# A change to a kernel

A Trainium2 kernel in raw Bass. Each change is traced through the code before it is run; then its result is given, and at the end why.

## The inputs

From the reference program:

~~~python
D_MODEL = 1024
BATCH = 1
SEQ = 128
DEPTH = 1
DEC_BATCH = 1
DEC_SEQ = 512
PAST_LEN = 128
GRID_W = 64
CHUNK = GRID_W
N_HEADS = 4
HEAD_DIM = 256
D_MLSTM = N_HEADS * HEAD_DIM
N_FGROUPS = 4
FGROUP_DIM = 128
D_FOURIER = N_FGROUPS * FGROUP_DIM
N_EXPERTS = 16
N_EGROUPS = 4
EXPERTS_PER_GROUP = N_EXPERTS // N_EGROUPS
TOP_K = 2
D_EXPERT = 512
ALPHA = (2 * DEPTH) ** 0.25
BETA = (8 * DEPTH) ** -0.25
LN_EPS = 1e-6
SPLIT_POINTS = (D_MLSTM, 2 * D_MLSTM, 3 * D_MLSTM, 4 * D_MLSTM, 4 * D_MLSTM + D_FOURIER,
                4 * D_MLSTM + D_FOURIER + D_MODEL, 4 * D_MLSTM + D_FOURIER + 2 * D_MODEL)
GATE_OFFSET = 4 * D_MLSTM + D_FOURIER + 2 * D_MODEL
N_IN = GATE_OFFSET + 4 * N_HEADS
kernel_name = "mlstm_fnet_gated_moe_diffusion_step"
_drawn_inputs = setup_inputs
def setup_inputs(seed: int = 0) -> dict:
    key = jax.random.key(seed)
    ks = jax.random.split(key, 26)
    nrm = lambda k, shape, s: jax.random.normal(k, shape, jnp.float32) * s
    b_in = nrm(ks[8], (DEPTH, N_IN), 0.02)
    f_bias = jax.random.uniform(ks[9], (DEPTH, 2 * N_HEADS), jnp.float32, 3.0, 6.0)
    b_in = b_in.at[:, GATE_OFFSET + 2 * N_HEADS:].add(f_bias)
    return {
        "x_prompt": nrm(ks[0], (BATCH, SEQ, D_MODEL), 1.0),
        "x_sample": nrm(ks[1], (DEC_BATCH, DEC_SEQ, D_MODEL), 1.0),
        "state_C": nrm(ks[2], (DEC_BATCH, DEPTH, 2, N_HEADS, HEAD_DIM, HEAD_DIM), 0.1),
        "state_n": nrm(ks[3], (DEC_BATCH, DEPTH, 2, N_HEADS, HEAD_DIM), 0.1),
        "state_m": nrm(ks[4], (DEC_BATCH, DEPTH, 2, N_HEADS), 1.0),
        "c": nrm(ks[5], (DEC_BATCH, D_MODEL), 1.0),
        "c_ctx": nrm(ks[6], (D_MODEL,), 1.0),
        "w_in": nrm(ks[7], (DEPTH, D_MODEL, N_IN), D_MODEL ** -0.5),
        "b_in": b_in,
        "w_a": nrm(ks[10], (DEPTH, D_MLSTM, D_MODEL), D_MLSTM ** -0.5),
        "w_b": nrm(ks[11], (DEPTH, D_FOURIER, D_MODEL), D_FOURIER ** -0.5),
        "w_out": nrm(ks[12], (DEPTH, D_MODEL, D_MODEL), BETA * D_MODEL ** -0.5),
        "g_head": 1.0 + nrm(ks[13], (DEPTH, D_MLSTM), 0.02),
        "ln1_g": 1.0 + nrm(ks[14], (DEPTH, D_MODEL), 0.02),
        "ln1_b": nrm(ks[15], (DEPTH, D_MODEL), 0.02),
        "ln2_g": 1.0 + nrm(ks[16], (DEPTH, D_MODEL), 0.02),
        "ln2_b": nrm(ks[17], (DEPTH, D_MODEL), 0.02),
        "w_ada": nrm(ks[18], (DEPTH, D_MODEL, 6 * D_MODEL), 0.5 * D_MODEL ** -0.5),
        "b_ada": nrm(ks[19], (DEPTH, 6 * D_MODEL), 0.02),
        "w_router": nrm(ks[20], (D_MODEL, N_EXPERTS), D_MODEL ** -0.5),
        "b_router": nrm(ks[21], (N_EXPERTS,), 0.01),
        "w_gate": nrm(ks[22], (DEPTH, N_EXPERTS, D_MODEL, D_EXPERT), D_MODEL ** -0.5),
        "w_up": nrm(ks[23], (DEPTH, N_EXPERTS, D_MODEL, D_EXPERT), D_MODEL ** -0.5),
        "w_down": nrm(ks[24], (DEPTH, N_EXPERTS, D_EXPERT, D_MODEL), BETA * D_EXPERT ** -0.5),
    }
def setup_inputs(seed=0):
    import zlib
    import numpy as np
    out = dict(_drawn_inputs(seed))
    spreads = {}
    factors = {'state_C': 8.0,
     'state_n': 8.0,
     'state_m': 8.0,
     'g_head': 46.721,
     'ln2_g': 23.254,
     'ln2_b': 23.386,
     'b_router': 19.143}
    for name, (base, spread) in spreads.items():
        noise = np.random.default_rng([zlib.crc32(name.encode()), seed]).standard_normal(out[name].shape)
        drawn = base * np.exp(spread * noise) if base else spread * noise
        out[name] = __import__('jax').numpy.asarray(drawn.astype(out[name].dtype))
    for name, factor in factors.items():
        out[name] = (out[name] * factor).astype(out[name].dtype)
    return out
~~~

## The kernel

This version passes the check below. Parts that the changes do not touch are left out, as marked.

~~~python
from contextlib import ExitStack
import numpy as np
import concourse.bass as bass
from concourse import mybir
F32 = mybir.dt.float32
F32R = mybir.dt.float32r
I32 = mybir.dt.int32
ALU = mybir.AluOpType
ACT = mybir.ActivationFunctionType
AX = mybir.AxisListType.X
P = 128
D = 1024
# ... lines 13 to 15 left out
NT = T // P
NL = TL // P
H, HD = 4, 256
NZ = 52
# ... lines 20 to 22 left out
E, EG, EPG = 16, 4, 4
DE = 512
SLOT_TILES = (2 * T + E * (P - 1)) // P
ROW_TILES = SLOT_TILES + 1
MAX_TILES = NT
ALPHA = 2.0 ** 0.25
# ... lines 29 to 31 left out
N_ADA = 6 * D // 512
FIRST_ADA = (0, 2)
LATE_ADA = N_ADA - 4
N_ZB = NZ // 4
# ... lines 36 to 44 left out
def build(nc, a):
    ctx = ExitStack()
    with ctx:
        def sb(name, shape, dt=F32):
            return ctx.enter_context(nc.sbuf_tensor(name, shape, dt))
        def pb(name):
            return ctx.enter_context(nc.psum_tensor(name, [P, 512], F32))
        def sem(name):
            return ctx.enter_context(nc.semaphore(name))
# ... lines 54 to 67 stand in the diff
        hT_hi = at("hT_hi", [P, KT, T], R1_AT)
        hT_lo = at("hT_lo", [P, KT, T], R3_AT)
        w_hl = at("w_hl", [P, 2, 2, KT, P], R2_AT)
        raw = [r2[:, 4096 + s * 2048:4096 + (s + 1) * 2048].rearrange("p (k n) -> p k n", k=KT) for s in range(2)]
        stack = zf[0:92, 0:P]
        wgate_raw = zf[:, 128:256].rearrange("p (k n) -> p k n", k=KT)
        wgate = zf[:, 256:1280].rearrange("p (k n) -> p k n", k=KT)
        xT = zf[:, 2048:7168].rearrange("p (k t) -> p k t", k=KT)
        h_tmp = [zf[:, 7168 + s * T:7168 + (s + 1) * T] for s in range(2)]
        wgate_hl = at("wgate_hl", [P, 2, KT, P], Z_AT + 4 * 8448)
        ada_first = [w.rearrange("p (k n) -> p k n", k=KT) for w in (r1[:, 0:4096], r3[:, 0:4096])]
        ada_end = [w.rearrange("p (k n) -> p k n", k=KT) for w in (r2[:, 0:2048], r2[:, 2048:4096], zf[:, 15872:17920], zf[:, 17920:19968])]
# ... lines 80 to 86 stand in the diff
        c0T = zf[:, ZV * T:ZV * T + 8 * 2 * 257].rearrange("p (j b v) -> p j b v", j=8, b=2)
        dp = [r2[:, s * 2048:(s + 1) * 2048].rearrange("p (s t) -> p s t", s=NL) for s in range(2)]
        qs = [r2[:, 4096 + s * 1024:4096 + (s + 1) * 1024].rearrange("p (b t) -> p b t", b=2) for s in range(2)]
        md = r2[:, 6144:6656]
        wq = r2[:, 6656:7168]
        ktok = r2[:, 2048:3072]
        n_out = [r2[0:2, 7168 + s * 512:7680 + s * 512] for s in range(2)]
# ... lines 94 to 122 left out
        xr = r3[:, :].rearrange("p (t d) -> p t d", t=NT)
        rows1 = r2[:, :].rearrange("p (r d) -> p r d", r=8)
        LN_SEEN, FIN_SEEN = 2, 2 + NT
        ROW_TILE = (NL, NL, None, None, 0, 0, 1, 1, 2, 2, 3, 3)
        G1L, G1C, S2L, S2C, H2L, H2C, LN1G, LN1B = range(8)
        h2 = r1[:, 0:5120].rearrange("p (t d) -> p t d", t=NT)
        h2T = [zf[:, 16384 + s * 1024:16384 + (s + 1) * 1024].rearrange("p (k t) -> p k t", k=KT) for s in range(2)]
        prob = r2[:, 0:80].rearrange("p (t e) -> p t e", t=NT)
        rt = r2[:, 80:560].rearrange("p (n t e) -> p n t e", n=6, t=NT)
# ... lines 132 to 137 stand in the diff
        in_tile_r = at("in_tile_r", [P, 2 * NT, ROW_TILES], R2_AT + 4 * 3328)
        chosen_r = at("chosen_r", [P, NT * E], R2_AT + 4 * 480)
        before_r = at("before_r", [P, P], Z_AT + 4 * 23552)
        ones_r = at("ones_r", [P, P], Z_AT + 4 * 23680)
        tile_f, row_f = r2[:, 3600:3610], r2[:, 3616:3626]
        NC = P + 2 * ROW_TILES + 2 * NT
        const_i = zf[:, 22528:22528 + NC].bitcast(I32)
# ... lines 145 to 151 left out
        hg = zf[:, 22528:23552]
# ... lines 153 to 167 left out
        before = sb("before", [P, P])
# ... lines 169 to 186 left out
        fin_mean, fin_sq, alpha_rstd = (late[:, 30 + NT * n:30 + NT * n + NT] for n in range(3))
        slot_i = late[:, 45:55].bitcast(I32)
        slot_tok = late[:, 56:56 + ROW_TILES].bitcast(I32)
# ... lines 190 to 194 left out
        mv = sb("mv", [P, 20, 2])
        rstd = sb("rstd", [P, 20])
# ... lines 197 to 204 left out
        bank = [pb(f"bank{n}") for n in range(8)]
# ... lines 206 to 218 left out
        ada_dve = sem("ada_dve")
# ... lines 220 to 223 left out
        h_hi = sem("h_hi")
        cols_ready = sem("cols_ready")
# ... lines 226 to 232 stand in the diff
        hT_ready = sem("hT_ready")
        wgate_ready = sem("wgate_ready")
# ... lines 235 to 240 left out
        dve_chain = sem("dve_chain")
        pool_chain = sem("pool_chain")
# ... lines 243 to 289 left out
        merged_lo_done = sem("merged_lo_done")
        y_mm = sem("y_mm")
# ... lines 292 to 302 stand in the diff
        logits_mm = sem("logits_mm")
        soft_in = sem("soft_in")
# ... lines 305 to 314 left out
        hg_full = sem("hg_full")
        cell_ready = sem("cell_ready")
        waited = sem("waited")
# ... lines 318 to 348 left out
        def _(sp):
# ... lines 350 to 354 left out
            def load_raw(src, blk, s):
                sp.dma_start(raw[s].rearrange("p k n -> p (k n)"), src[bass.ds(blk, 1)].rearrange("b p n -> (b p) n")).then_inc(raw_full[s], 16)
            def load_late(m, s):
                sp.dma_start(ada_ring[s].rearrange("p k n -> p (k n)"), a["w_ada_blocks"][bass.ds(m + 4, 1)].rearrange("b p n -> (b p) n")).then_inc(ada_full[s], 16)
# ... lines 359 to 373 left out
            def load_raws(i, late):
                for s in range(2):
                    sp.wait_ge(w_lo, 4 * i + 2 * s - 2)
                    load_raw(a["w_in_blocks"], 2 * i + s, s)
                    if late:
                        sp.wait_ge(ada_dve, 32 * i + 16 * s + 16)
# ... lines 380 to 390 stand in the diff
                         zeros[:, :].unsqueeze(1).to_broadcast([P, (SLOT_TILES - E) * KT, P])).then_inc(y_stored, 16)
            sp.wait_ge(rows_turned, 12)
# ... lines 393 to 419 left out
            sp.dma_start(xr[:, 0:NL, :].rearrange("p t d -> p (t d)"), a["x_rows"][:, 0:NL * D]).then_inc(x_loaded, 16)
            sp.wait_ge(y_mm, KT)
            sp.dma_start(wo_raw[1].rearrange("p k n -> p (k n)"), a["w_out_halves"][1]).then_inc(wo_loaded, 16)
            sp.wait_ge(mod_stored, 16)
            for r, src in ((G1L, mod_d[0, 2 * D:3 * D]), (G1C, mod_d[1, 2 * D:3 * D])):
                sp.dma_start(rows1[:, r, :], src.partition_broadcast(P)).then_inc(x_loaded, 16)
            sp.wait_ge(y_gated, KT)
            sp.dma_start(xr[:, NL, :], a["x_rows"][:, NL * D:NT * D]).then_inc(x_loaded, 16)
            for s, rows in enumerate((((S2L, mod_d[0, 4 * D:5 * D]), (H2L, mod_d[0, 3 * D:4 * D]), (LN1G, a["ln1_g"][0, :]), (LN1B, a["ln1_b"][0, :])),
                                      ((S2C, mod_d[1, 4 * D:5 * D]), (H2C, mod_d[1, 3 * D:4 * D])))):
                for r, src in rows:
                    sp.dma_start(rows1[:, r, :], src.partition_broadcast(P)).then_inc(rows1_loaded[s], 16)
            def load_gate_up(e, which=(0, 1)):
                for w, name, full, lo in [((g_raw, "w_gate_rows", wg_full, g_lo), (u_raw, "w_up_rows", wu_full, u_lo))[n] for n in which]:
                    if not (isinstance(e, int) and e == 0):
                        sp.wait_ge(lo, 2 * e)
                    sp.dma_start(w, a[name][bass.ds(e, 1)].rearrange("e p n -> (e p) n")).then_inc(full, 16)
            def load_down(e):
                if not (isinstance(e, int) and e == 0):
                    sp.wait_ge(d_lo, 2 * e)
                sp.dma_start(d_raw, a["w_down_rows"][bass.ds(e, 1)].rearrange("e p n -> (e p) n")).then_inc(wd_full, 16)
# ... lines 441 to 467 left out
        def _(pool):
            chain = [0]
            def then(ins):
                chain[0] += 1
                ins.then_inc(pool_chain, 1)
                pool.wait_ge(pool_chain, chain[0])
# ... lines 474 to 504 left out
            nc.gpsimd.memset(row_keep[:, :], 1.0).then_inc(pool_chain, 1)
            nc.gpsimd.memset(neg_keep[:, :], -1.0).then_inc(pool_chain, 1)
            chain[0] += 2
            pool.wait_ge(pool_chain, chain[0])
            for g in range(2):
                nc.gpsimd.memset(row_keep[64 * g:64 * g + 1, :], 0.0).then_inc(pool_setup, 1)
                nc.gpsimd.memset(neg_keep[64 * g:64 * g + 1, :], 0.0).then_inc(pool_setup, 1)
            pool.wait_ge(hT_ready, KT)
# ... lines 513 to 519 stand in the diff
                nc.gpsimd.dma_start(a["new_m"][0, 0, 0, :].rearrange("(h o) -> h o", o=1), bm_row[0:4, T - 1:T]).then_inc(small_stored, 16)
                nc.gpsimd.dma_start(a["new_m"][0, 0, 1, :].rearrange("(h o) -> h o", o=1), bm_row[32:36, TL:TL + 1]).then_inc(small_stored, 16)
            for m in range(KT):
                pool.wait_ge(y_gated, m + 1)
                nc.gpsimd.tensor_tensor(z[:, ZGA + m, :], z[:, ZGA + m, :], z[:, ZGB + m, :], ALU.add).then_inc(merged, 1)
            pool.wait_ge(y_mm, KT)
            nc.gpsimd.iota(const_i[:, 0:P], pattern=[[1, P]], base=-P, channel_multiplier=0).then_inc(pool_chain, 1)
            nc.gpsimd.iota(const_i[:, P:P + ROW_TILES], pattern=[[P, ROW_TILES]], base=0, channel_multiplier=0).then_inc(pool_chain, 1)
            nc.gpsimd.iota(const_i[:, P + ROW_TILES:P + 2 * ROW_TILES], pattern=[[1, ROW_TILES]], base=1, channel_multiplier=0).then_inc(pool_chain, 1)
            nc.gpsimd.iota(const_i[:, P + 2 * ROW_TILES:NC], pattern=[[0, 2], [P, NT]], base=0, channel_multiplier=1).then_inc(pool_chain, 1)
# ... lines 530 to 545 stand in the diff
                    pool.wait_ge(hg_turned, j)
                    gather(j)
            pool.wait_ge(y_stored, 16 * last_one + 48)
            pool.sem_inc(waited, 1)
            for tt in range(NT):
                for k in range(2):
                    nc.gpsimd.indirect_dma_start(yg[tt][k], None, y_d[0:SLOT_TILES * P, :], bass.IndirectOffsetOnAxis(ap=slot_i[:, k * NT + tt:k * NT + tt + 1], axis=0)).then_inc(yg_loaded[tt], 16)
        @block.scalar
        def _(act):
            A = nc.scalar.activation
            chain = [0]
            def then(ins):
                chain[0] += 1
                ins.then_inc(act_chain, 1)
                act.wait_ge(act_chain, chain[0])
            act.dma_start(mod, a["b_ada"][0, :].partition_broadcast(2)).then_inc(stack_loaded, 16)
            act.wait_ge(cols_ready, 1)
            A(cond[:, :], cols[:, 0:16], ACT.Silu).then_inc(cond_ready, 1)
            def high(full, f, first=False, u=None):
# ... lines 565 to 568 left out
                A(w_hl[:, f % 2, 0], raw[f // 2][:, :, (f % 2) * P:(f % 2 + 1) * P], ACT.Copy).then_inc(w_hi, 1)
            for k in range(KT):
# ... lines 571 to 574 left out
                scale, shift = mcols[:, 8 + k, :], mcols[:, k, :]
# ... lines 576 to 582 left out
                A(hT_hi[:, k, :], h_tmp[k % 2], ACT.Copy).then_inc(h_hi, 1)
                if k == 3:
                    act.wait_ge(wgate_ready, 1)
                    A(wgate_hl[:, 0], wgate, ACT.Copy).then_inc(wgate_hi, 1)
# ... lines 587 to 591 left out
            for n, dst in enumerate((gate_i, gate_f)):
                for b in range(2):
                    A(dst[:, b * TH:(b + 1) * TH], bank[6 + b][64 * n:64 * n + GR, 0:TH], ACT.Copy).then_inc(gates_out, 1)
            act.wait_ge(gate_abs, 1)
            then(A(tmp_g, tmp_g, ACT.Exp))
            A(tmp_g, tmp_g, ACT.Ln, bias=ones[0:GR, 0:1]).then_inc(gates_out, 1)
            def z_block(b, last=False, fifth=False, gate=False):
# ... lines 599 to 605 stand in the diff
                        first_half.then_inc(z_out, 1)
                    else:
                        act.wait_ge(w_used, 4 * b + f + 1)
                        A(z[:, bass.ds(4 * b + f, 1), TH:T].rearrange("p a t -> p (a t)"), bank[2 * (f % 2) + 1][:, 0:TH], ACT.Sigmoid,
                          bias=cols[:, bass.ds(16 + 4 * b + f, 1)]).then_inc(z_out, 1)
# ... lines 611 to 615 left out
            A(em_col[:, :, :], bank[7][:, 0:5 * GR].rearrange("p (t g) -> p t g", t=NT), ACT.Exp, scale=-1.0).then_inc(gate_cols, 1)
            with act.Fori(2, 4) as i:
# ... lines 618 to 624 stand in the diff
            act.wait_ge(ctx_md, 1)
            for j in range(8):
                last = A(dc[:, j, :], dc[:, j, :], ACT.Exp, bias=a_col[:, NL, gate_row(j):gate_row(j) + 1])
            last.then_inc(ctx_d, 1)
            with act.Fori(ZGA // 4, N_ZB - 2) as i:
# ... lines 630 to 633 left out
            for n in range(0, 12, 2):
                act.wait_ge(rows_turned, n + 1)
                if n == 2:
                    A(ktok[:, 0:512], bank[2][:, :], ACT.Copy, scale=HD ** -0.5).then_inc(rows_act, 1)
                else:
                    A(vaug[:, ROW_TILE[n], 0:2, 0:HD], bank[n % 4][:, :].rearrange("p (h v) -> p h v", h=2), ACT.Copy).then_inc(rows_act, 1)
# ... lines 640 to 659 left out
            for s in range(2):
                act.wait_ge(state_mm, 1 + s)
                A(n_out[s], bank[5 + s][0:2, :], ACT.Copy).then_inc(state_out, 1)
            for q in range(8):
# ... lines 664 to 666 left out
                A(c_out[q % 6], bank[5 + (q + 2) % 3][:, :], ACT.Copy).then_inc(state_out, 1)
# ... lines 668 to 691 left out
            A(four_pc[:, :, :].rearrange("p n t -> p (n t)"), bank[1][:, 0:256], ACT.Copy).then_inc(four_out, 1)
            then(A(four_qc[:, :, :].rearrange("p n t -> p (n t)"), bank[1][:, 256:512], ACT.Copy))
            act.wait_ge(four_mm, 5)
            A(four_q[:, 1, :], bank[0][:, 0:ODD], ACT.Copy, scale=row_keep[:, 0:1]).then_inc(four_out, 1)
            for g in range(2):
                A(four_qc[64 * g:64 * g + 1, :, :].rearrange("p n t -> p (n t)"), bank[0][64 * g:64 * g + 1, 256:512], ACT.Copy).then_inc(four_out, 1)
            act.wait_ge(four_mm, 6)
            A(four_mid[:, :], bank[3][0:NG, 0:HALF], ACT.Copy).then_inc(four_out, 1)
            def wa_high(m):
                act.wait_ge(r2_loaded, 32)
                A(wa_hi[m % 3][:, :, :], wa_sb[:, :, m * P:(m + 1) * P], ACT.Copy).then_inc(w_hi, 1)
# ... lines 703 to 705 left out
            for k in range(KT):
                act.wait_ge(yin_ready, k + 1)
                A(yin_hi[:, k, :], z[:, ZO + k, :], ACT.Copy).then_inc(yin_hi_done, 1)
            wa_high(1)
            wa_high(2)
            def merged_high(m):
                act.wait_ge(merged, m + 1)
                A(merged_hi[:, m, :], z[:, ZGA + m, :], ACT.Copy).then_inc(merged_hi_done, 1)
            YR = (2, 5)
            for m in range(KT):
# ... lines 716 to 718 left out
                A(yb_mix[m % 2][:, 0:HALF], bank[YR[m % 2]][:, 0:HALF], ACT.Copy).then_inc(yb_copied, 1)
                act.wait_ge(wo_loaded, 16)
                A(wo_hi[0][:, m, :], wo_raw[0][:, m, :], ACT.Copy).then_inc(wo_hi_done, 1)
# ... lines 722 to 727 left out
            for k in range(KT):
                A(wo_hi[1][:, k, :], wo_raw[1][:, k, :], ACT.Copy).then_inc(wo_hi_done, 1)
            def split_high(hl, w, full, hi, e, halves=range(2)):
                act.wait_ge(full, 16 * e + 16)
                n = hl.shape[2] // 2
                for b in halves:
                    A(hl[:, 0, b * n:(b + 1) * n], w[:, b * 2048:(b + 1) * 2048].rearrange("p (k n) -> p k n", k=n), ACT.Copy).then_inc(hi, 1)
            for tt in range(NT + 2):
                if tt >= 2:
                    for n in range(2):
                        act.wait_ge(h2_turned, 2 * tt + n - 3)
                        if tt >= 4:
                            act.wait_ge(logits_mm, tt - 3)
                        A(h2T[tt % 2][:, 4 * n:4 * n + 4, :].rearrange("p k t -> p (k t)"), bank[2 + n][:, :], ACT.Copy).then_inc(h2T_ready, 1)
# ... lines 742 to 750 stand in the diff
                    A(before_r[:, :], before[:, :], ACT.Copy)
                    A(ones_r[:, :], ones[:, :], ACT.Copy)
# ... lines 753 to 756 left out
            def rows_high(j):
                act.wait_ge(hg_turned, j + 1)
                for n in range(2):
                    A(hgT_hl[:, 0, n * 512:(n + 1) * 512], bank[2 + n][:, :], ACT.Copy).then_inc(rows_hi, 1)
            def aT_high(n, hl=aT_hl):
                act.wait_ge(a_turned, n)
                A(hl[:, 0, :], bank[4][:, :], ACT.Copy).then_inc(aT_hi, 1)
            def store_y(n):
                act.wait_ge(down_mm, n)
                act.wait_ge(y_stored, 16 * n)
                A(y_sb[:, 0:512], bank[5][:, :], ACT.Copy).then_inc(y_out, 1)
                A(y_sb[:, 512:D], bank[6][:, :], ACT.Copy).then_inc(y_out, 1)
                act.wait_ge(y_out, 2 * n)
                act.dma_start(y_d[bass.ds(P * n - P, P), :], y_sb).then_inc(y_stored, 16)
            def step(j, e, first=False, last_of_expert=False, last_of_all=False, split=False):
# ... lines 772 to 781 left out
                if last_of_all:
                    aT_high(j + 1, aT_end)
                    for r, src in ((G2L, mod_d[0, 5 * D:6 * D]), (G2C, mod_d[1, 5 * D:6 * D]),
                                   (LN2G, a["ln2_g"][0, :]), (LN2B, a["ln2_b"][0, :])):
                        act.dma_start(rows2[:, r, :], src.partition_broadcast(P)).then_inc(rows2_loaded, 16)
# ... lines 787 to 799 left out
            def expert(e, lo, last, first=False):
                ahead = not (isinstance(e, int) and e == E - 1)
                only = last
                with act.If(lo < last):
                    step(lo, e, first=first)
                    split_down(e)
                    with act.Fori(1, MAX_TILES - 1) as t:
# ... lines 807 to 810 left out
                    step(last, e, last_of_expert=ahead, last_of_all=not ahead)
                with act.If(only < lo + 1):
# ... lines 813 to 818 stand in the diff
            expert(0, 0, last, first=True)
            with act.Fori(1, E - 1) as e:
# ... lines 821 to 824 left out
            for n in range(2):
                act.wait_ge(end_out, n + 1)
                act.dma_start(y_d[bass.ds(P * last, P), n * 512:n * 512 + 512], y_end[:, n * 512:n * 512 + 512]).then_inc(y_stored, 16)
            for tt in range(NT):
# ... lines 829 to 832 left out
                A(rstd[:, tt:tt + 1], fin_sq[:, tt:tt + 1], ACT.Sqrt, scale=1.0 / D, bias=eps_col[:, 0:1]).then_inc(std_ready, 1)
        @block.tensor
        def _(pe):
            MM = nc.tensor.matmul
# ... lines 837 to 858 left out
            for s in range(2):
                pe.wait_ge(ada_dve, 8 * s + 8)
# ... lines 861 to 863 left out
            pe.wait_ge(mod_ready, 2)
# ... lines 865 to 915 left out
            for n in range(2 * NT):
                src = (gate_i, bm_row)[n // NT]
# ... lines 918 to 1136 left out
            def spin(count, b):
                for _ in range(count):
# ... lines 1139 to 1148 stand in the diff
            for n in range(2 * NT):
                last = MM(bank[7][:, 0:ROW_TILES], in_row_r[:, n, :], in_tile_r[:, n, :], start=(n == 0), stop=(n == 2 * NT - 1))
            last.then_inc(routing_mm, 1)
            def turn_rows(j):
                pe.wait_ge(hg_full, 16 * j + 16)
# ... lines 1154 to 1234 left out
        def _(dve):
            V = nc.vector
            chain = [0]
            def then(ins):
                chain[0] += 1
                ins.then_inc(dve_chain, 1)
                dve.wait_ge(dve_chain, chain[0])
# ... lines 1242 to 1313 left out
            def late_half(m, s, full, half):
                if half == 0:
                    dve.wait_ge(ada_full[s], 16 * full)
                for k in range(4 * half, 4 * half + 4):
                    for c in range(2):
                        acc, col = ada_acc[s][c], cond[:, 8 * c + k:8 * c + k + 1]
                        if k == 0:
                            V.tensor_scalar(acc, ada_ring[s][:, k, :], col, None, ALU.mult).then_inc(ada_dve, 1)
                        else:
                            dve.wait_ge(ada_dve, 16 * m + 2 * k + c + 31)
                            V.scalar_tensor_tensor(out=acc, in0=ada_ring[s][:, k, :], scalar=col, in1=acc, op0=ALU.mult, op1=ALU.add).then_inc(ada_dve, 1)
            def late_mod(m, s):
                dve.wait_ge(late_mm, m + 1)
                rows = mod[:, bass.ds(512 * m + 2048, 512)]
                V.tensor_tensor(rows, bank[4 + s][0:2, :], rows, ALU.add).then_inc(mod_ready, 1)
            late_half(0, 0, 1, 0)
            dve.wait_ge(gates_out, 4)
            V.tensor_scalar(gate_i, gate_i, gbias[:, 0:1], None, ALU.add).then_inc(dve_chain, 1)
            V.memset(zero_row, 0.0).then_inc(dve_chain, 1)
            V.memset(b_row, 0.0).then_inc(dve_chain, 1)
            V.memset(m_row, 0.0).then_inc(dve_chain, 1)
# ... lines 1335 to 1337 left out
            def gate_stage():
# ... lines 1339 to 1352 left out
                then(V.tensor_tensor(bm_row, b_row, m_row, ALU.add))
                V.tensor_scalar_mul(neg_m[:, :], m_row, -1.0).then_inc(gate_rows, 1)
            def z_block(b, last=False, late=False, first=False, fourth=False, fifth=False, gate=False):
# ... lines 1356 to 1361 stand in the diff
                        low(4 * b + f + 2, (f + 2) % 4)
                    if late or (fifth and f == 0):
# ... lines 1364 to 1371 left out
            dve.wait_ge(gate_turned, 1)
            V.tensor_copy(a_col[:, :, :], bank[6][:, 0:5 * GR].rearrange("p (t g) -> p t g", t=NT)).then_inc(gate_cols, 1)
# ... lines 1374 to 1387 stand in the diff
            dve.wait_ge(ctx_mm, 1)
            for d in range(2):
                last = V.tensor_tensor(dc[:, 4 * d:4 * d + 4, :], bank[5 + d][:, :].rearrange("p (j t) -> p j t", j=4),
                                       mask_neg[:, d, :].unsqueeze(1).to_broadcast([P, 4, P]), ALU.add)
# ... lines 1392 to 1404 left out
            V.memset(vaug[:, :, :, HD:HD + 1], 1.0).then_inc(dve_chain, 1)
            chain[0] += 1
            def ctx_rows(d):
# ... lines 1408 to 1416 left out
                for h in range(H):
# ... lines 1418 to 1420 left out
                    else:
                        V.scalar_tensor_tensor(out=out, in0=bank[4 + h][:, 0:HD], scalar=ctx_inv[:, 4 + h:5 + h], in1=out, op0=ALU.mult, op1=ALU.add).then_inc(ctx_num_out, 1)
# ... lines 1423 to 1432 left out
            def masked(q):
                d = q % 2
                dve.wait_ge(m_mm, q + 1)
                V.tensor_tensor(md.rearrange("p (b t) -> p b t", b=NL), bank[4][:, :].rearrange("p (b t) -> p b t", b=NL),
                                mask_neg[:, d, :].unsqueeze(1).to_broadcast([P, NL, P]), ALU.add).then_inc(md_ready, 1)
# ... lines 1438 to 1540 left out
            def wo_low(n, k):
                dve.wait_ge(wo_hi_done, n * KT + k + 1)
                V.tensor_tensor(wo_lo[n][:, k, :], wo_raw[n][:, k, :], wo_hi[n][:, k, :].bitcast(F32), ALU.subtract).then_inc(wo_lo_done, 1)
            def low_merged(m):
                dve.wait_ge(merged_hi_done, m + 1)
                V.tensor_tensor(merged_lo[:, m, :], z[:, ZGA + m, :], merged_hi[:, m, :].bitcast(F32), ALU.subtract).then_inc(merged_lo_done, 1)
            for m in range(KT):
# ... lines 1548 to 1551 left out
                V.tensor_tensor(mix[:, TL - 1:HALF - 1:-1], mix[:, 1:HALF - 1], bank[bb][:, HALF:TL], ALU.subtract).then_inc(dve_chain, 1)
# ... lines 1553 to 1566 left out
            def projected(n, tt):
# ... lines 1568 to 1571 left out
                then(V.tensor_tensor(o[:, :], o[:, :], rows1[:, G1L if tt < NL else G1C, half], ALU.mult))
                V.scalar_tensor_tensor(out=xr[:, tt, half], in0=xr[:, tt, half], scalar=ALPHA, in1=o[:, :], op0=ALU.mult, op1=ALU.add).then_inc(o_out, 1)
                dve.wait_ge(o_out, i + 1)
                return V.bn_stats(bn[:, 2 * tt + n, :], xr[:, tt, half])
            for tt in range(NT):
                projected(0, tt).then_inc(dve_chain, 1)
                chain[0] += 1
# ... lines 1579 to 1589 stand in the diff
                V.tensor_scalar_add(rstd[:, tt:tt + 1], mv[:, tt, 1:2], EPS).then_inc(var_ready, 1)
                then(V.scalar_tensor_tensor(out=h2[:, tt, :], in0=x, scalar=mv[:, tt, 0:1], in1=rows1[:, S2L + c, :], op0=ALU.subtract, op1=ALU.mult))
                dve.wait_ge(std_ready, LN_SEEN + tt + 1)
                then(V.reciprocal(rstd[:, tt:tt + 1], rstd[:, tt:tt + 1]))
                for n in range(2):
# ... lines 1595 to 1600 stand in the diff
                    dve.wait_ge(hi, 2 * e + b + 1)
                    V.tensor_tensor(hl[:, 1, b * n:(b + 1) * n], w[:, b * 2048:(b + 1) * 2048].rearrange("p (k n) -> p k n", k=n),
                                    hl[:, 0, b * n:(b + 1) * n].bitcast(F32), ALU.subtract).then_inc(lo, 1)
# ... lines 1604 to 1609 left out
            V.tensor_tensor(prob[:, :, :], prob[:, :, :], rs[:, 0, 0:NT].unsqueeze(2).to_broadcast([P, NT, E]), ALU.subtract).then_inc(soft_in, 1)
# ... lines 1611 to 1634 left out
            top_bc = rs[:, 5, 0:NT].unsqueeze(2).to_broadcast([P, NT, EG])
# ... lines 1636 to 1638 left out
            then(V.tensor_reduce(rs[:, 5, 0:NT], mask_g, AX, ALU.max))
            then(V.tensor_tensor(mask_g, mask_g, top_bc, ALU.is_equal))
# ... lines 1641 to 1658 stand in the diff
            V.tensor_scalar_add(last_tile[:, :], est[0:1, 1, :], -1.0).then_inc(slots_ready, 1)
            slots = slot_f[:, :, :].rearrange("p k t -> p (k t)")
            def by_slot(row, n):
                return row.unsqueeze(1).to_broadcast([P, 2 * NT, n])
            def along(col, n):
                return col.unsqueeze(2).to_broadcast([P, 2 * NT, n])
# ... lines 1665 to 1669 left out
            V.tensor_tensor(in_tile_r[:, :, :], in_tile, along(tok_f, ROW_TILES), ALU.mult).then_inc(dve_chain, 1)
            chain[0] += 1
            V.tensor_tensor(in_row_r[:, :, :], along(row_f, P), by_slot(row_less, P), ALU.is_equal).then_inc(routing_in, 1)
            dve.wait_ge(dve_chain, chain[0])
# ... lines 1674 to 1677 left out
            V.tensor_copy(slot_tok[:, :], bank[7][:, 0:ROW_TILES]).then_inc(table_ready, 1)
# ... lines 1679 to 1692 left out
            def aT_low(n, hl=aT_hl):
                dve.wait_ge(aT_hi, n)
                V.tensor_tensor(hl[:, 1, :], bank[4][:, :], hl[:, 0, :].bitcast(F32), ALU.subtract).then_inc(aT_ready, 1)
# ... lines 1696 to 1732 left out
                        split_down(e)
            dve.wait_ge(slots_ready, 1)
# ... lines 1735 to 1746 stand in the diff
                expert(e, lo, last)
            lo, last = tiles_of(dve, E - 1)
# ... lines 1749 to 1756 left out
            def combined(tt):
# ... lines 1758 to 1765 left out
                V.tensor_tensor(y, y, xr[:, tt, :], ALU.add).then_inc(fin_in, 1)
            combined(0)
            for tt in range(NT):
# ... lines 1769 to 1774 left out
                for half in ((slice(0, D),) if tt < NT - 1 else (slice(0, 512), slice(512, D))):
                    V.scalar_tensor_tensor(out=out[:, half], in0=out[:, half], scalar=rstd[:, tt:tt + 1], in1=rows2[:, LN2B, half], op0=ALU.mult, op1=ALU.add).then_inc(out_ready, 1)
# ... lines 1777 to 1811 left out
~~~

## The check

Each version is built for the chip and then run in the instruction-level simulator with its race detector on. The run must end, and the outputs must be finite and agree with the reference within bounds. A version can fail by a data race, a semaphore race, a deadlock, NaN or inf, wrong values, a read of memory that it has not written, or a refusal by the build. The simulator fills memory that was never written with NaN and refuses most reads of bytes that still belong to an earlier tile. The race detector takes semaphore waits and drains, with what follows from them, as order. Queue order serves between TensorE's matmuls and transposes, except in the row-tile case below; on another engine it does not order a compute instruction's write after an earlier compute instruction's read, whatever the distance. It also counts as data races, when nothing orders them, two engines on one PSUM bank and 32-partition quadrant, reads included; two matmuls from different row tiles of one tiling mode into one bank and quadrant; and two Pool instructions in which different Q7 cores both read or both write the same 16 partitions, the cores being counted from each operand's start partition. A wait on an engine's compute instruction covers its earlier compute instructions. Most reads of SBUF or PSUM bytes last written under another tensor's name are refused, padding included.

## Change 1, to the kernel above

~~~diff
--- before.py
+++ after.py
@@ -54,14 +54,15 @@
         mod_d = nc.dram_tensor("mod_d", (2, 6 * D), F32, kind="Internal").ap()
         h2_d = nc.dram_tensor("h2_d", (T, D), F32, kind="Internal").ap()
         y_d = nc.dram_tensor("y_d", ((SLOT_TILES + MAX_TILES) * P, D), F32, kind="Internal").ap()
-        Z_AT = -(-nc.sbuf_base // 32) * 32
+        Z_AT = -(-nc.sbuf_base // 256) * 256
         R1_AT = Z_AT + 4 * NZ * T
-        R2_AT = R1_AT + 4 * 5160
+        R2_AT = R1_AT + 4 * 5184
         R3_AT = R2_AT + 4 * 8192
         def at(name, shape, offset, dt=F32R):
             return nc.alloc_sbuf_tensor_at(name, shape, dt, offset=offset)
+        before_z = sb("before_z", [P, (Z_AT - nc.sbuf_base) // 4]) if Z_AT > nc.sbuf_base else None
         z = sb("z", [P, NZ, T])
-        r1 = sb("r1", [P, 5160])
+        r1 = sb("r1", [P, 5184])
         r2 = sb("r2", [P, 8192])
         r3 = sb("r3", [P, 5120])
         zf = z[:, :, :].rearrange("p f t -> p (f t)")
@@ -80,7 +81,6 @@
         ada_ring = [zf[:, 11776 + s * 4096:15872 + s * 4096].rearrange("p (k n) -> p k n", k=KT) for s in range(2)]
         ada_acc = [[zf[:, 19968 + (2 * s + c) * 512:19968 + (2 * s + c + 1) * 512] for c in range(2)] for s in range(2)]
         mod = zf[0:2, 22016:28160]
-        ln1_two = [zf[0:2, 17920 + n * D:17920 + (n + 1) * D] for n in range(2)]
         mod_ends = [mod[:, 0:2 * D].rearrange("c (g n) -> c g n", g=2)[:, :, 512 + 256 * n:768 + 256 * n] for n in range(2)]
         gate_i, gate_f, log_f, tmp_g, b_row, m_row, zero_row, bm_row = (zf[0:GR, 28160 + n * T:28160 + (n + 1) * T] for n in range(8))
         vaug = r1[:, 0:NT * H * 257].rearrange("p (t h v) -> p t h v", t=NT, h=H)
@@ -132,6 +132,7 @@
         rs = r2[:, 560:800].rearrange("p (n g) -> p n g", n=12)
         cnt5 = r2[:, 800:880].rearrange("p (e t) -> p e t", e=E)
         est = r2[:, 880:944].rearrange("p (n e) -> p n e", n=4)
+        cum = r2[:, 944:1040].rearrange("p (t e) -> p t e", e=E)
         tile_ge = r2[:, 1664:1924].rearrange("p (n j) -> p n j", j=ROW_TILES)
         in_tile = r2[:, 3328:3588].rearrange("p (n j) -> p n j", j=ROW_TILES)
         in_row_r = at("in_row_r", [P, 2 * NT, P], R2_AT + 4 * 2048)
@@ -226,7 +227,6 @@
         cond_ready = sem("cond_ready")
         mod_ready = sem("mod_ready")
         mod_stored = sem("mod_stored")
-        ln1_loaded = sem("ln1_loaded")
         cols_turned = sem("cols_turned")
         mcols_ready = sem("mcols_ready")
         xT_loaded = (x_loaded, sem("xT_rest_loaded"))
@@ -292,11 +292,13 @@
         y_gated = sem("y_gated")
         merged = sem("merged")
         rows1_loaded = [sem(f"rows1_loaded{s}") for s in range(2)]
+        rows1_ready = sem("rows1_ready")
         o_mm = sem("o_mm")
         o_out = sem("o_out")
+        latent_rows = sem("latent_rows")
         x1_ready = sem("x1_ready")
-        ln1b_scaled = sem("ln1b_scaled")
         h2_ready = sem("h2_ready")
+        x1_normed = sem("x1_normed")
         h2_stored = sem("h2_stored")
         h2_turned = sem("h2_turned")
         h2T_ready = sem("h2T_ready")
@@ -380,11 +382,7 @@
                         load_late(2 * i + s, s)
             with sp.Fori(1, LATE_ADA // 2) as i:
                 load_raws(i, True)
-            load_raws(LATE_ADA // 2, False)
-            sp.wait_ge(ada_dve, 32 + 16 * LATE_ADA)
-            for n, src in enumerate((a["ln1_g"], a["ln1_b"])):
-                sp.dma_start(ln1_two[n], src[0, :].partition_broadcast(2)).then_inc(ln1_loaded, 16)
-            with sp.Fori(LATE_ADA // 2 + 1, N_ZB) as i:
+            with sp.Fori(LATE_ADA // 2, N_ZB) as i:
                 load_raws(i, False)
             sp.wait_ge(pool_setup, 3)
             sp.dma_start(y_d[E * P:SLOT_TILES * P, :].rearrange("(p r) (c n) -> p (r c) n", p=P, n=P),
@@ -513,7 +511,7 @@
             nc.gpsimd.dma_start(m0_bc[:, :], a["state_m"].rearrange("a b d h -> (a b d h)").partition_broadcast(P)).then_inc(misc_loaded, 16)
             nc.gpsimd.dma_start(wr_sb[:, :, :], a["w_router"].rearrange("(k p) n -> p k n", p=P)).then_inc(misc_loaded, 16)
             nc.gpsimd.dma_start(br_bc[:, :], a["b_router"].partition_broadcast(P)).then_inc(misc_loaded, 16)
-            pool.wait_ge(mod_ready, N_ADA + 1)
+            pool.wait_ge(mod_ready, N_ADA)
             nc.gpsimd.dma_start(mod_d, mod).then_inc(mod_stored, 16)
             pool.wait_ge(gate_rows, 1)
             with nc.allow_non_contiguous_dma(reason="a few words"):
@@ -530,16 +528,32 @@
             chain[0] += 4
             pool.wait_ge(pool_chain, chain[0])
             nc.gpsimd.tensor_copy(const_f, const_i).then_inc(const_ready, 1)
+            pool.wait_ge(rows1_loaded[0], 16 * 4)
+            pool.wait_ge(rows1_loaded[1], 16 * 2)
+            row_tmp = h2[:, NL - 1, :]
+            then(nc.gpsimd.tensor_scalar_add(rows1[:, S2C, :], rows1[:, S2C, :], 1.0))
+            then(nc.gpsimd.tensor_tensor(row_tmp, rows1[:, S2C, :], rows1[:, LN1B, :], ALU.mult))
+            then(nc.gpsimd.tensor_tensor(rows1[:, H2C, :], rows1[:, H2C, :], row_tmp, ALU.add))
+            nc.gpsimd.tensor_tensor(rows1[:, S2C, :], rows1[:, S2C, :], rows1[:, LN1G, :], ALU.mult).then_inc(rows1_ready, 1)
+            pool.wait_ge(latent_rows, 1)
+            pool.wait_ge(rows1_ready, 1)
+            nc.gpsimd.tensor_scalar_mul(rows1[:, LN1G, :], rows1[:, LN1G, :], ALPHA).then_inc(pool_chain, 1)
+            chain[0] += 1
+            then(nc.gpsimd.tensor_scalar_mul(rows1[:, LN1B, :], rows1[:, LN1B, :], ALPHA))
+            for tt in range(NT):
+                pool.wait_ge(x1_normed, tt + 1)
+                then(nc.gpsimd.tensor_tensor(xr[:, tt, :], xr[:, tt, :], rows1[:, LN1G, :], ALU.mult))
+                nc.gpsimd.tensor_tensor(xr[:, tt, :], xr[:, tt, :], rows1[:, LN1B, :], ALU.add).then_inc(x1_ready, 1)
             pool.wait_ge(table_ready, 1)
             pool.wait_ge(h2_stored, 16 * NT)
             pool.wait_ge(o_mm, 2 * NT)
             def gather(j):
                 nc.gpsimd.tensor_copy(tok_cell[:, :], slot_tok[:, bass.ds(j, 1)]).then_inc(cell_ready, 1)
-                pool.wait_ge(cell_ready, j)
+                pool.wait_ge(cell_ready, j + 1)
                 pool.sem_inc(waited, 1)
                 nc.gpsimd.indirect_dma_start(hg, None, h2_d, bass.IndirectOffsetOnAxis(ap=tok_cell[:, :], axis=0)).then_inc(hg_full, 16)
-            nc.gpsimd.indirect_dma_start(hg, None, h2_d, bass.IndirectOffsetOnAxis(ap=slot_tok[:, 0:1], axis=0)).then_inc(hg_full, 16)
             last_one = last_of_all(pool)
+            gather(0)
             with pool.Fori(1, SLOT_TILES) as j:
                 with pool.If(j < last_one + 1):
                     pool.wait_ge(hg_full, 16 * j)
@@ -599,7 +613,7 @@
                 for f in range(4):
                     act.wait_ge(z_mm, 4 * b + f + 1)
                     if fifth and f == 2:
-                        act.wait_ge(ada_dve, 32 + 16 * LATE_ADA)
+                        act.wait_ge(mod_stored, 16)
                     first_half = A(z[:, bass.ds(4 * b + f, 1), 0:TH].rearrange("p a t -> p (a t)"), bank[2 * (f % 2)][:, 0:TH], ACT.Sigmoid if gate else ACT.Identity,
                                    bias=cols[:, bass.ds(16 + 4 * b + f, 1)])
                     if not gate:
@@ -618,7 +632,6 @@
                 z_block(i)
             z_block(4, fifth=True)
             z_block(5)
-            act.wait_ge(mod_stored, 16)
             with act.Fori(ZO // 4, ZU // 4) as i:
                 z_block(i, gate=True)
             z_block(ZU // 4)
@@ -742,9 +755,6 @@
                 if tt < NT:
                     act.wait_ge(var_ready, LN_SEEN + tt + 1)
                     A(rstd[:, tt:tt + 1], rstd[:, tt:tt + 1], ACT.Sqrt).then_inc(std_ready, 1)
-                if tt == 0:
-                    act.wait_ge(rows1_loaded[0], 16 * 4)
-                    A(rows1[:, LN1B, :], rows1[:, LN1B, :], ACT.Copy, scale=ALPHA).then_inc(ln1b_scaled, 1)
                 if tt == NT:
                     act.wait_ge(o_mm, 2 * NT)
                     split_high(g_hl, g_raw, wg_full, g_hi, 0, halves=(0,))
@@ -813,6 +823,7 @@
                     step(lo, e, first=first, last_of_expert=ahead, last_of_all=not ahead, split=not ahead)
                     if ahead:
                         split_down(e)
+            act.wait_ge(x1_ready, NT)
             act.wait_ge(slots_ready, 1)
             last = first_last(act)
             rows_high(0)
@@ -1139,10 +1150,8 @@
                     MM(bank[b][:, 0:P], before[:, :], ones[:, :], start=True, stop=True)
             spin(20, 6)
             pe.wait_ge(routing_in, 1)
-            for t in range(1, NT + 1):
-                MM(bank[5][:, t * E:(NT + 1) * E], ones_r[:, :], chosen_r[:, 0:(NT + 1 - t) * E], start=(t == 1), stop=False)
-            MM(bank[5][:, E:NT * E], before_r[:, :], chosen_r[:, E:NT * E], start=False, stop=False)
-            last = MM(bank[5][:, 0:E], before_r[:, :], chosen_r[:, 0:E], start=False, stop=True)
+            MM(bank[5][:, 0:NT * E], before_r[:, :], chosen_r[:, :], start=True, stop=True)
+            last = MM(bank[5][:, NT * E:2 * NT * E], ones_r[:, :], chosen_r[:, :], start=True, stop=True)
             last.then_inc(routing_mm, 1)
             spin(24, 6)
             pe.wait_ge(routing_in, 2)
@@ -1356,6 +1365,8 @@
                 for f in range(4):
                     if not gate:
                         dve.wait_ge(w_used, 4 * b + f + 1)
+                        if fifth and f == 2:
+                            dve.wait_ge(mod_stored, 16)
                         V.tensor_tensor(z[:, bass.ds(4 * b + f, 1), TH:T].rearrange("p a t -> p (a t)"), bank[2 * (f % 2) + 1][:, 0:TH],
                                         cols[:, bass.ds(16 + 4 * b + f, 1)].to_broadcast([P, TH]), ALU.add).then_inc(z_out2, 1)
                     if not last or f < 2:
@@ -1374,14 +1385,7 @@
             z_block(2, late=True)
             z_block(3, late=True, fourth=True)
             z_block(4, fifth=True)
-            dve.wait_ge(ln1_loaded, 2 * 16)
-            dve.wait_ge(mod_ready, N_ADA)
-            shift2, scale2 = mod[:, 3 * D:4 * D], mod[:, 4 * D:5 * D]
-            then(V.scalar_tensor_tensor(out=ln1_two[1], in0=scale2, scalar=1.0, in1=ln1_two[1], op0=ALU.add, op1=ALU.mult))
-            then(V.tensor_tensor(shift2, shift2, ln1_two[1], ALU.add))
-            V.scalar_tensor_tensor(out=scale2, in0=scale2, scalar=1.0, in1=ln1_two[0], op0=ALU.add, op1=ALU.mult).then_inc(mod_ready, 1)
             z_block(5)
-            dve.wait_ge(mod_stored, 16)
             with dve.Fori(ZO // 4, ZU // 4) as i:
                 z_block(i, gate=True)
             z_block(ZU // 4)
@@ -1579,11 +1583,19 @@
                 if tt == 1:
                     for k in range(KT):
                         wo_low(1, k)
-            dve.wait_ge(rows1_loaded[0], 16 * 4)
+                if tt == 2:
+                    dve.wait_ge(rows1_loaded[0], 16 * 4)
+                    row_tmp = h2[:, 0, :]
+                    then(V.tensor_scalar_add(rows1[:, S2L, :], rows1[:, S2L, :], 1.0))
+                    then(V.tensor_tensor(row_tmp, rows1[:, S2L, :], rows1[:, LN1B, :], ALU.mult))
+                    then(V.tensor_tensor(rows1[:, H2L, :], rows1[:, H2L, :], row_tmp, ALU.add))
+                    V.tensor_tensor(rows1[:, S2L, :], rows1[:, S2L, :], rows1[:, LN1G, :], ALU.mult).then_inc(latent_rows, 1)
+            dve.wait_ge(latent_rows, 1)
             for tt in range(NT):
                 c = 0 if tt < NL else 1
                 if tt >= NL - 1:
                     dve.wait_ge(rows1_loaded[1], 16 * 2)
+                    dve.wait_ge(rows1_ready, 1)
                 x = xr[:, tt, :]
                 then(projected(1, tt))
                 then(V.bn_aggr(mv[:, tt, :], bn[:, 2 * tt:2 * tt + 2, :]))
@@ -1595,6 +1607,7 @@
                     half = slice(n * 512, (n + 1) * 512)
                     h = h2[:, tt, half]
                     V.scalar_tensor_tensor(out=h, in0=h, scalar=rstd[:, tt:tt + 1], in1=rows1[:, H2L + c, half], op0=ALU.mult, op1=ALU.add).then_inc(h2_ready, 1)
+                V.tensor_scalar(x, x, mv[:, tt, 0:1], rstd[:, tt:tt + 1], ALU.subtract, ALU.mult).then_inc(x1_normed, 1)
             def split_low(hl, w, hi, lo, e, halves=range(2)):
                 n = hl.shape[2] // 2
                 for b in halves:
@@ -1641,18 +1654,21 @@
             then(V.tensor_tensor(R[0], R[0], wide(6), ALU.mult))
             then(V.tensor_tensor(R[2], R[2], wide(6), ALU.mult))
             V.tensor_tensor(chosen_r[:, :].rearrange("p (g e) -> p g e", e=EPG), R[0], R[2], ALU.add).then_inc(routing_in, 1)
+            V.memset(cum[:, 0, :], 0.0).then_inc(dve_chain, 1)
             V.memset(est[:, 3, :], 0.0).then_inc(dve_chain, 1)
-            V.tensor_scalar_mul(alpha_rstd[:, :], rstd[:, 0:NT], ALPHA).then_inc(dve_chain, 1)
             chain[0] += 2
             dve.wait_ge(routing_mm, 1)
             dve.wait_ge(dve_chain, chain[0])
-            cnt = bank[5][:, NT * E:(NT + 1) * E]
+            for t in range(NT):
+                then(V.tensor_tensor(cum[:, t + 1, :], cum[:, t, :], bank[5][:, (NT + t) * E:(NT + t + 1) * E], ALU.add))
+            cnt = cum[:, NT, :]
             then(V.tensor_tensor(cnt5[:, :, :], cnt.unsqueeze(2).to_broadcast([P, E, NT]), thresh[:, :].unsqueeze(1).to_broadcast([P, E, NT]), ALU.is_gt))
             then(V.tensor_reduce(est[:, 0, :], cnt5[:, :, :], AX, ALU.add))
             then(V.tensor_tensor_scan(est[:, 1, :], est[:, 0, :], est[:, 3, :], 0.0, ALU.add, ALU.add))
             then(V.tensor_tensor(est[:, 2, :], est[:, 1, :], est[:, 0, :], ALU.subtract))
             then(V.tensor_scalar_mul(est[:, 2, :], est[:, 2, :], float(P)))
-            then(V.tensor_tensor(rt[:, 3], bank[5][:, 0:NT * E].rearrange("p (t e) -> p t e", t=NT), est[:, 2, :].unsqueeze(1).to_broadcast([P, NT, E]), ALU.add))
+            then(V.tensor_tensor(rt[:, 3], bank[5][:, 0:NT * E].rearrange("p (t e) -> p t e", t=NT), cum[:, 0:NT, :], ALU.add))
+            then(V.tensor_tensor(rt[:, 3], rt[:, 3], est[:, 2, :].unsqueeze(1).to_broadcast([P, NT, E]), ALU.add))
             for k, n in enumerate((0, 2)):
                 then(V.tensor_tensor(rt[:, 4], rt[:, 3], rt[:, n], ALU.mult))
                 then(V.tensor_reduce(slot_f[:, k, :], rt[:, 4], AX, ALU.add))
@@ -1735,12 +1751,6 @@
             last = first_last(dve)
             split_low(u_hl, u_raw, u_hi, u_lo, 0, halves=(1,))
             rows_low(0)
-            dve.wait_ge(ln1b_scaled, 1)
-            for tt in range(NT):
-                x = xr[:, tt, :]
-                then(V.scalar_tensor_tensor(out=x, in0=x, scalar=mv[:, tt, 0:1], in1=rows1[:, LN1G, :], op0=ALU.subtract, op1=ALU.mult))
-                V.scalar_tensor_tensor(out=x, in0=x, scalar=alpha_rstd[:, tt:tt + 1], in1=rows1[:, LN1B, :], op0=ALU.mult, op1=ALU.add).then_inc(x1_ready, 1)
-            dve.wait_ge(x1_ready, NT)
             expert(0, 0, last, first=True)
             with dve.Fori(1, E - 1) as e:
                 lo, last = tiles_of(dve, e)
~~~

### Trace

1. The diff in order.
   - `Z_AT` rounds to 256, `before_z` pads up to it, and `r1` grows from 5160 to 5184 words.
   - `ln1_two` goes. `cum` is `r2[:, 944:1040]`.
   - Semaphores `ln1_loaded` and `ln1b_scaled` go. `rows1_ready`, `latent_rows` and `x1_normed` arrive.
   - SP drops the ln1 loads.
   - Pool waits `mod_ready` 12, combines the context rows, scales LN1G/LN1B, finishes x1, and does `gather(0)` through `tok_cell`.
   - ACT waits `mod_stored` in block 4, loses the LN1B scaling, and waits `x1_ready`.
   - PE does two routing matmuls in bank 5.
   - DVE waits `mod_stored` in block 4, combines the latent rows at `tt == 2`, normalises x, and sums `cum`. Its x1 loop goes.

2. Layout. T=640, so z is 4*52*640 = 133120 bytes = 520*256. r1 is now 20736 = 81*256 and r2 is 32768. `R1_AT`, `R2_AT` and `R3_AT` use the same sizes as the `sb` calls, and `before_z` moves the base to `Z_AT`, so names and addresses agree. Growth is 96 bytes plus under 256 of padding. The other tensors are left out, so no total can be formed.

3. Does `cum` hit a neighbour? `est` ends at 944 and `tile_ge` starts at 1664. 96/16 gives 6 rows, and the indices run 0 to NT=5. The old contents are rows G1L and G1C, last read in `projected`, whose multiply is under `then`. It is written and read as r2. Among printed buffers it is clear.

4. Block 4 waits. The printed ring and accumulators span zf 11776:22016 and `mod` 22016:28160. Block 4 f=1 ends at 18*640 = 11520, so f=2 is the first write into the ring, and ACT now waits `mod_stored` there. That store follows `mod_ready` 12, which follows every `late_mod` and its `late_mm`, hence `ada_dve` too. So the removed `ada_dve` wait and the later `mod_stored` waits are covered.

5. Can that wait hang? DVE waits at f=2 and must have issued all twelve `mod_ready` increments before. The condition `late or (fifth and f == 0)` puts the last late work at f=0; its body is left out. The old DVE waited for `N_ADA` after block 4, so nothing later supplies the count. Pool's printed waits before the store (`hT_ready`, `mod_ready`) need nothing from later blocks. No cycle shows.

6. SP. `load_raws` for i=4 and the loop 5..12 become one loop 4..12, the same loads. `ln1_two` has no reader left.

7. Row algebra. S2 becomes 1+scale, then row_tmp = S2*LN1B, H2 += row_tmp, S2 *= LN1G. That is what the removed `mod` edit produced. DVE does rows 2 and 4 and Pool rows 3 and 5. Each dependent pair has `then` between. The waits of 64 and 32 match four and two DMAs. All operands are SBUF, legal for Pool, at start partition 0, so each core stays on its own partitions.

8. Is LN1G/LN1B scaled while someone still reads it? Pool waits `latent_rows` 1, attached to DVE's last read of LN1G, with the LN1B read chained before it, and `rows1_ready` 1 for its own read. DVE reads S2C/H2C only at tt=4, and waits `rows1_ready` from tt=3. Pool gives `rows1_ready` before waiting `latent_rows`, so there is no cycle.

9. Is the scratch in r1 free? DVE uses `h2[:, 0, :]`, r1[0:1024], at tt=2 of the first loop. Pool uses `h2[:, NL - 1, :]`, r1[3072:4096], after the rows load, which SP issues after `y_gated` 8. Before this change h2 tile 0 was written only after `projected(1, 0)`. If `wo_hi[0]` or `wo_raw[1]` lay in r1, PE or DVE could still be reading it. Their addresses are left out, so this cannot be settled; nothing printed puts them there. Between the two engines, DVE's own h2 tile 3 write comes after `rows1_ready`, and row_tmp was read under `then` before that.

10. x1. In trip tt the STT reading x is under `then`, and the reciprocal is under `then`; then `V.tensor_scalar(x, x, mean, rstd, subtract, mult)` gives `x1_normed` tt+1. Both scalars are fp32. Pool at tt=0 waits 1, at tt=2 waits 3, at tt=4 waits 5, multiplies under `then`, adds, and brings `x1_ready` to 5. The value is normed*ALPHA*g + ALPHA*b, as before. DVE next touches xr in `combined`.

11. With the DVE wait on `x1_ready` gone, what orders DVE after Pool? ACT waits `x1_ready` 5 before `rows_high(0)`, and `rows_low(0)` depends on the `rows_hi` increments that follow. The work before it (the `u_hl` split) already preceded the x1 loop in the old order, so it did not overlap those rows. What ACT owes Pool, `std_ready` among it, is given earlier, so this wait ends.

12. Routing. bank5[0:80] = before^T chosen, and [80:160] = ones^T chosen, both start=True. The Trainium skill's PSUM page says `first_mm` clears bits over the bank, not data, and neither group accumulates later, so the first result stays. `cum[t+1] = cum[t] + total[t]`: cum[1] is tile 0's count, cum[3] three tiles', cum[5] all. Slot = within-tile prefix + cum[t] + expert base, equal to the old sum. Each DVE op has one PSUM input. `cum[:, 0, :]` is memset and waited for: two increments, chain += 2. PE moves to banks 6 and 7 while DVE reads bank 5.

13. Gather. j=0: copy, `cell_ready` 1, wait 1. j=1: wait 2 after `hg_full` 16. Last j: wait j+1. `tok_cell` is rewritten only after the earlier gather's full count. The old wait of j becomes j+1 because of the extra copy. `last_of_all` needs `slots_ready`, which DVE gives before `table_ready`.

14. Weighing. Every count and ordering formed from printed lines closes. The riskiest new access is the early scratch in r1, whose earlier tenants are left out; between the two engines it is closed by `dve.wait_ge(rows1_ready, 1)`. A race there is possible but unsupported, so the forecast is a pass.

Verdict before the run: it passes the check (chance of passing: 73 in 100).

### Result

The version failed with a data race.

~~~text
RaceCondition: Single-core race (core 0)
WRITE(hT_lo_50) without proper synchronization with prior op WRITE(r2) that updates raw_full1 to 16, but this WRITE only waited on raw_full1 >= 0. The prior op is SDMA packets on HWDGE queue of SP (qSPDynamicHW) engines 0,1,2,3,4,5,6,7,8,9,10,11,12,13,14,15 (#16 on engine 0).
Prior Instruction I-96 :  SP DMACopy out=[dt.float32@r2_set+6144:[[8192, 128], [1, 2048]]] in=[dt.float32@w_in_blocks_set+262144:[[2048, 128], [1, 2048]]] queue=qSPDynamicHW mode=Copy oob_is_err=True cce_op=AluOpType.bypass single_packet=False ant_dge_precooked=True  update:S[raw_full1]+=16
Current Instruction I-6534 : DVE TensorTensor wait:S[h_hi]>=1 out=[dt.float32r@hT_lo_50_set:[[5120, 128], [1, 640]]] in=[dt.float32@z_set+7168:[[33280, 128], [1, 640]], dt.float32@hT_hi_49_set:[[5120, 128], [1, 640]]] op=AluOpType.subtract  update:S[hT_ready]++1
~~~

## Trying a fix

DVE's k=0 write of `hT_lo`, placed at `R3_AT`, overlaps SP's load of `raw[1]`, `r2[:, 6144:8192]`; the write has waited for nothing on `raw_full1`. By `R3_AT = R2_AT + 4 * 8192` the two only touch, so the allocated r2 must lie beyond `R2_AT`. Step 2 took `before_z` to move the base exactly to `Z_AT`. Likely `nc.sbuf_base` is no multiple of 32 while each tensor starts on one, as the old rounding implies. `before_z` then starts at the rounded base but has the length counted from the unrounded one; it ends past `Z_AT`, and z, r1, r2 and r3 start 32 bytes late. A repair can size the padding from its real start. Doing so at `before_z` moves all four names back together and keeps the 256 alignment.

~~~diff
--- before.py
+++ after.py
@@ -55,5 +55,6 @@
         h2_d = nc.dram_tensor("h2_d", (T, D), F32, kind="Internal").ap()
         y_d = nc.dram_tensor("y_d", ((SLOT_TILES + MAX_TILES) * P, D), F32, kind="Internal").ap()
-        Z_AT = -(-nc.sbuf_base // 256) * 256
+        first_at = -(-nc.sbuf_base // 32) * 32
+        Z_AT = -(-first_at // 256) * 256
         R1_AT = Z_AT + 4 * NZ * T
         R2_AT = R1_AT + 4 * 5184
@@ -61,5 +62,5 @@
         def at(name, shape, offset, dt=F32R):
             return nc.alloc_sbuf_tensor_at(name, shape, dt, offset=offset)
-        before_z = sb("before_z", [P, (Z_AT - nc.sbuf_base) // 4]) if Z_AT > nc.sbuf_base else None
+        before_z = sb("before_z", [P, (Z_AT - first_at) // 4]) if Z_AT > first_at else None
         z = sb("z", [P, NZ, T])
         r1 = sb("r1", [P, 5184])
~~~

The padding now runs from the first 32-byte boundary to `Z_AT`, a whole number of 32-byte units, so z starts at `Z_AT` and r2 ends at `R3_AT`. The space total cannot grow. Two risks remain: the start rule is inferred from the old rounding, and the race came early, so a later fault may be hidden, chiefly the scratch in `h2[:, 0, :]` and `h2[:, NL - 1, :]` whose earlier tenants are left out. A pass is likely. Chance of passing: 77 in 100.

The patched version passed the check.

The pass confirms the cause: the patch changes the layout only where `nc.sbuf_base` is no multiple of 32, so the base is not one. The exact shift of 32 bytes was not shown, and the patched version was not run on a chip. It cures the fault, adds no wait and gives up nothing of the change. Every printed `at` offset derives from `Z_AT`, so no other printed place needs mending; `at` calls in left-out lines cannot be checked here.

## Why change 1 failed

The rule that decides the case is that a pad's length has to be counted from the address at which the allocator really starts it. The rule comes from the code: the passing kernel's `-(-nc.sbuf_base // 32) * 32` protected these lines, since with no pad beneath `z` it gave the very boundary on which the allocator placed `z`.

A chip would be harmed (not run): the addresses overlap, and later `load_raw` transfers into `raw[1]` would overwrite `hT_lo` values, those of the first eight tokens in its k = 0 slice if the shift is 32 bytes.

The trace in hindsight. Step 2 failed where it says "`before_z` moves the base to `Z_AT`, so names and addresses agree". It multiplied out only `z`, `r1` and `r2`, and took the pad to begin at `nc.sbuf_base` itself. The removed rounding to 32 was the evidence against that. Trying one base off by 16 bytes gives a pad that ends 16 bytes past `Z_AT`, and `z` one 32-byte step late.

With `r2` at exactly 8192 words and `hT_lo` at `R3_AT`, the step had what it needed to see that any later start makes `raw[1]` spill. Step 14 ranked the r1 scratch as the riskiest access; the patched version keeps that scratch unchanged, and the check raises nothing there.

To carry over. When a change pads up to a hand-computed address beneath fixed-offset aliases, compute the pad's start with the allocator's own rounding and try a base that is not a multiple of it; then compare where each named tensor ends with where the next alias begins.
